# A change to a kernel

A Trainium2 kernel in raw Bass. Each change is traced through the code before it is run; then its result is given, and at the end why.

## The inputs

From the reference program:

~~~python
D_MODEL = 1024
BATCH = 1
SEQ = 256
DEPTH = 1
POOL_WIDTH = D_MODEL // 2
POOL_WINDOWS = (2, 4, 8, 16)
POOL_GROUPS = len(POOL_WINDOWS)
POOL_GC = POOL_WIDTH // POOL_GROUPS
HEAD_DIM = 64
ATTN_HEADS = (D_MODEL // 2) // HEAD_DIM
ATTN_WIDTH = ATTN_HEADS * HEAD_DIM
MOBA_BLOCK = 256
MOBA_TOPK = 3
QUERY_CHUNK = 64
ROPE_THETA = 500000.0
ROT_DIM = HEAD_DIM // 4
N_BRANCH = 2
IN_WIDTH = 2 * POOL_WIDTH + 4 * ATTN_WIDTH + N_BRANCH * D_MODEL
EPS = 1e-6
DEPTH_2 = 2
CHUNK = 64
Q_BLOCK = 128
N_HEADS_SB = 8
N_HEADS_DIFF = 4
N_HEADS_CHUNK = D_MODEL // HEAD_DIM
D_SB = N_HEADS_SB * HEAD_DIM
D_DIFF = N_HEADS_DIFF * 2 * HEAD_DIM
D_MIX = D_SB + D_DIFF
D_IN_EVEN = 3 * D_SB + 3 * D_DIFF
ROT_DIM_2 = HEAD_DIM // 4
LEFT_CHUNKS = 8
BAND = (LEFT_CHUNKS + 1) * CHUNK
REL_CLIP = 128
N_REL = 2 * REL_CLIP + 1
D_FF_DENSE = 2816
N_EXPERTS = 8
TOP_K = 2
D_FF_EXPERT = 3584
RMS_EPS = 1e-6
N_EVEN = (DEPTH_2 + 1) // 2
N_ODD = DEPTH_2 // 2
F32 = jnp.float32
DEPTH_3 = 2
def setup_inputs(seed=0):
    out = dict(first_inputs(seed))
    for name, value in second_inputs(seed + 1).items():
        if name != "x":
            out[name + "_2"] = value
    for name, value in third_inputs(seed + 2).items():
        if name != "x":
            out[name + "_3"] = value
    return out
def setup_inputs(seed=0):
    import zlib
    import numpy as np
    out = dict(_drawn_inputs(seed))
    spreads = {}
    factors = {'b_ada': 2.69,
     'ev_q_norm_2': 3.016,
     'od_attn_norm_2': 2.671,
     'od_q_norm_2': 3.609,
     'od_k_norm_2': 3.009,
     'nsa_pe_k_3': 64.0,
     'nsa_pe_v_3': 4.875,
     'norm_g_3': 3.029,
     'nsa_w_ck1_3': 4.294,
     'nsa_w_ck2_3': 4.076}
    for name, (base, spread) in spreads.items():
        noise = np.random.default_rng([zlib.crc32(name.encode()), seed]).standard_normal(out[name].shape)
        drawn = base * np.exp(spread * noise) if base else spread * noise
        out[name] = jnp.asarray(drawn.astype(out[name].dtype))
    for name, factor in factors.items():
        out[name] = (out[name] * factor).astype(out[name].dtype)
    return out
~~~

## The kernel

This version passes the check below. Parts that the changes do not touch are left out, as marked.

~~~python
from contextlib import ExitStack
import numpy as np
import concourse.bass as bass
from concourse import mybir
F32 = mybir.dt.float32
F32R = mybir.dt.float32r
BF16 = mybir.dt.bfloat16
I32 = mybir.dt.int32
ALU = mybir.AluOpType
ACT = mybir.ActivationFunctionType
AX = mybir.AxisListType
S = 256
TT = S // 128
D = 1024
KD = D // 128
# ... lines 16 to 23 left out
NEXP = 8
# ... lines 25 to 29 left out
CPAD = 32
# ... lines 31 to 56 left out
def shape_constants():
# ... lines 58 to 63 left out
    end = (np.arange(128) % CPAD) * 16 + 31
# ... lines 65 to 83 left out
def build(nc, t):
    ctx = ExitStack()
    with ctx:
# ... lines 87 to 90 left out
        X = sb("X", [128, TT, D])
        XTH = sb("XTH", [128, KD, S], F32R)
        XTL = sb("XTL", [128, KD, S], F32R)
        HTH = sb("HTH", [128, 4, S], F32R)
        HTL = sb("HTL", [128, 4, S], F32R)
        P = sb("P", [128, TT, 5120])
        QT = sb("QT", [128, 8, S])
        KT = sb("KT", [128, 8, S])
        O = sb("O", [128, TT, D])
# ... lines 100 to 116 left out
        stat = sb("stat", [128, 64])
# ... lines 118 to 122 left out
        bank = [ctx.enter_context(nc.psum_tensor(f"bank{b}", [128, 512], F32)) for b in range(8)]
        E = [scr[:, 384 * i:384 * i + 384] for i in range(3)]
        E_KEYS, E_COLS = KT[:, 4:6, :].rearrange("p a s -> p (a s)")[:, 0:384], P[:, 0, 512:896]
        PT = [scr[:, 1152:1536], scr[:, 1536:1920]]
        RW = scr[:, 0:KD * NEXP].rearrange("p (k e) -> p k e", e=NEXP)
# ... lines 128 to 141 left out
        def kcols(w, c0, n, k0=0, nk=KD):
# ... lines 143 to 153 left out
        in1_order = [1024, 1536, 2048, 0, 512, 2560, 3072, 3584, 4096, 4608]
# ... lines 155 to 188 left out
        NF = len(ff)
        c_gate, c_up, c_down = [None] * NF, [None] * NF, [None] * NF
        for f, (c0, n) in enumerate(ff):
# ... lines 192 to 195 left out
        c_in3 = [cols(w["od_w_qkv_2"], 512 * i, 512) for i in range(6)]
# ... lines 197 to 239 left out
        consumed = sem("consumed")
# ... lines 241 to 244 left out
        def beyond(n, count):
            end = n + 1
# ... lines 247 to 258 left out
        const_set = sem("const_set")
# ... lines 260 to 264 left out
        proj_act = sem("proj_act")
        tall_set, tall_turned = sem("tall_set"), sem("tall_turned")
        scored, maxed, exped, turned, copied, valued, grouped = (
            sem(x) for x in ("scored", "maxed", "exped", "turned", "copied", "valued", "grouped"))
        base = {"turn": 0, "turn_act": 0, "turn_dve": 0, "proj_act": 0, "unit": 0, "group": 0}
        class Transposes:
            def __init__(self, items, split=False, banks=(4, 5, 6, 7)):
                self.banks = banks
                self.items, self.n, self.split = items, -(-len(items) // 2), split
                self.b, self.ba, self.bd = base["turn"], base["turn_act"], base["turn_dve"]
                self.na = self.n if split else (self.n + 1) // 2
                self.nd = self.n if split else self.n // 2
                base["turn"] += self.n
                base["turn_act"] += self.na
                base["turn_dve"] += self.nd
            def pe(self, pe, ready=lambda i: None, first=0, end=None):
                for i in range(first, self.n if end is None else end):
                    ready(i)
                    if i >= 4 and self.split:
                        pe.wait_ge(turn_dve, self.bd + i - 3)
                    elif i >= 4:
                        pe.wait_ge(turn_dve if i % 2 else turn_act, (self.bd if i % 2 else self.ba) + (i - 4) // 2 + 1)
                    for j, (src, _, _) in enumerate(self.items[2 * i:2 * i + 2]):
                        for tt in range(TT):
                            last = nc.tensor.transpose(self.at(i)[:, j * S + tt * 128:j * S + tt * 128 + 128],
                                                       src(tt), ident[:, :])
                    last.then_inc(turn_ready, 1)
            def act(self, act, first=0, end=None):
                for i in range(first, self.n if end is None else end, 1 if self.split else 2):
                    act.wait_ge(turn_ready, self.b + i + 1)
                    for j, (_, dest, scale) in enumerate(self.items[2 * i:2 * i + 2]):
                        last = nc.scalar.activation(dest[0] if self.split else dest, self.at(i)[:, j * S:j * S + S],
                                                    ACT.Copy, scale=1.0 if scale is None else scale)
                    last.then_inc(turn_act, 1)
# ... lines 299 to 316 left out
            def wait(self, eng):
                eng.wait_ge(turn_act, self.ba + self.na)
                if self.nd:
                    eng.wait_ge(turn_dve, self.bd + self.nd)
            def wait_tiles(self, eng, n):
                eng.wait_ge(turn_dve, self.bd + -(-n // 2))
        class HeadTransposes:
            def __init__(self, queries, keys):
                self.groups = [(False, *q) for q in queries] + [(True, *k) for k in keys]
                self.n = len(self.groups)
                self.b, self.ba, self.bd = base["turn"], base["turn_act"], base["turn_dve"]
                self.na, self.nd = (self.n + 1) // 2, self.n // 2
                base["turn"] += self.n
                base["turn_act"] += self.na
                base["turn_dve"] += self.nd
            def pe(self, pe, first=0, end=None):
                for i in range(first, self.n if end is None else end):
                    key, srcs, _, _ = self.groups[i]
                    if i >= 4:
                        pe.wait_ge(turn_dve if i % 2 else turn_act, (self.bd if i % 2 else self.ba) + (i - 4) // 2 + 1)
                    for j, src in enumerate(srcs):
                        for tt in range(TT):
                            at_ = j * S + (1 - tt if key else tt) * 128
                            last = nc.tensor.transpose(bank[4 + i % 4][:, at_:at_ + 128], src(tt), ident[:, :])
                    last.then_inc(turn_ready, 1)
            def act(self, act, first=0, end=None):
                for i in range(first, self.n if end is None else end, 2):
                    key, _, dest, how = self.groups[i]
                    src = bank[4 + i % 4][:, :]
                    act.wait_ge(turn_ready, self.b + i + 1)
                    nc.scalar.activation(dest, src, ACT.Copy, scale=how).then_inc(turn_act, 1)
            def dve(self, dve, first=0, end=None):
                for i in range(first + 1, self.n if end is None else end, 2):
                    key, _, dest, how = self.groups[i]
                    src = bank[4 + i % 4][:, :]
                    dve.wait_ge(turn_ready, self.b + i + 1)
                    nc.vector.tensor_scalar(dest, src, how, None, ALU.mult).then_inc(turn_dve, 1)
            def wait(self, eng):
                eng.wait_ge(turn_act, self.ba + self.na)
                eng.wait_ge(turn_dve, self.bd + self.nd)
            def wait_queries(self, eng):
                eng.wait_ge(turn_act, self.ba + 2)
                eng.wait_ge(turn_dve, self.bd + 2)
        def three(out, x, wt, k, start, stop, check=False):
            nc.tensor.matmul(out, x[0], wt[0][:, k, :], start=start, stop=False, skip_group_check=check)
# ... lines 362 to 374 stand in the diff
                steps += [(c, part) for c in range(by_parts, len(self.jobs)) for part in range(len(self.jobs[c][0]))]
                for c, part in steps:
                    chunks, width, _, _ = self.jobs[c]
                    if part == 0 and c in beside:
                        beside[c]()
                    if part == 0 and c >= max(2, by_parts):
                        pe.wait_ge(proj_act, self.ba + c - 1)
# ... lines 382 to 385 left out
                    if c == self.narrow:
# ... lines 387 to 411 left out
            def turn_columns(self, pe, n):
                width = self.jobs[self.narrow][1]
                pe.wait_ge(tall_set, n)
                for tt in range(TT):
                    last = nc.tensor.transpose(self.narrow_tokens(tt), self.tall[:, tt * 128:tt * 128 + 128],
                                               ident[0:width, 0:width])
                last.then_inc(tall_turned, 1)
            def narrow_act(self, act, n):
                _, width, dest, func = self.jobs[self.narrow]
                act.wait_ge(tall_turned, n)
                for tt in range(TT):
                    last = nc.scalar.activation(dest(tt), self.narrow_tokens(tt), func,
                                                scale=stat[:, self.scale + tt:self.scale + tt + 1])
                last.then_inc(proj_act, 1)
            def act(self, act, beside={}, during={}):
                for c, (chunks, width, dest, func) in enumerate(self.jobs):
# ... lines 428 to 431 left out
                    if c == self.narrow:
                        nc.scalar.activation(self.tall, bank[2 * c % 4][0:width, 0:S], ACT.Copy).then_inc(tall_set, 1)
# ... lines 434 to 441 left out
            def dve(self, dve, beside={}, during={}):
                for c, (chunks, _, _, _) in enumerate(self.jobs):
                    split_until(dve, beyond(chunks[-1][0], SPLIT - 1))
                    if c in during:
                        during[c]()
                    if c in beside:
                        dve.wait_ge(proj_act, self.ba + c + 1)
                        beside[c]()
            def wait(self, eng):
                eng.wait_ge(proj_act, self.ba + len(self.jobs))
        class OutProduct:
            def __init__(self, chunks, lhs, outs=None, part_ps=None):
                self.chunks, self.lhs = chunks, lhs
                self.outs, self.part_ps = outs or (lambda half, tt: bank[2 * tt + half]), part_ps or out_ps
# ... lines 456 to 487 left out
            def wait(self, eng):
                used(eng, self.chunks[-1][0])
        class Attention:
            def __init__(self, units, dv, bias, finish, pe_mask=None, bias_ready=None, fourth=E_COLS, spare_ready=None):
                self.spare_ready = spare_ready
                self.units, self.dv, self.bias, self.finish = units, dv, bias, finish
                self.pe_mask, self.bias_ready = pe_mask, bias_ready
                self.E = E + [fourth]
                self.G = 512 // dv
                self.u, self.g = base["unit"], base["group"]
                base["unit"] += len(units)
                base["group"] += len(units) // self.G
            def score_bank(self, i):
                return bank[(2 if i // 2 == 1 else 4) + i % 2]
            def scores(self, pe, p):
# ... lines 503 to 518 left out
            def turn(self, pe, j):
                pe.wait_ge(exped, self.u + j + 1)
                if j >= 2:
                    pe.wait_ge(copied, self.u + j - 1)
                for c in range(3):
                    last = nc.tensor.transpose(bank[6 + j % 2][:, c * 128:c * 128 + 128],
                                               self.E[j % 4][:, c * 128:c * 128 + 128], ident[:, :])
                last.then_inc(turned, 1)
            def weigh(self, pe, j):
                g, uu = j // self.G, j % self.G
                pe.wait_ge(copied, self.u + j + 1)
                if uu == 0 and g >= 2:
                    pe.wait_ge(grouped, self.g + g - 1)
                v, p, o = self.units[j][2], PT[j % 2], slice(uu * self.dv, (uu + 1) * self.dv)
                nc.tensor.matmul(bank[g % 2 * 2][:, o], p[:, 0:128], v(0), start=True, stop=True,
                                 skip_group_check=True)
                nc.tensor.matmul(bank[g % 2 * 2 + 1][:, o], p[:, 128:256], v(1), start=True, stop=False,
# ... lines 536 to 557 stand in the diff
                        act.wait_ge(grouped, self.g + g - 1)
                    for t0, (a, n) in enumerate(((0, 128), (128, 256))):
                        e = self.E[i % 4][:, a:a + n]
                        last = nc.scalar.activation(e, e, ACT.Exp, bias=nmax[:, i % 4, t0:t0 + 1], scale=-1.0,
                                                    accum_out=rs[:, g % 2, t0, uu:uu + 1])
                    last.then_inc(exped, 1)
            def highest(self, dve, i):
                if self.bias_ready:
                    self.bias_ready(dve, i)
                dve.wait_ge(scored, self.u + i + 1)
                if i >= 4:
                    dve.wait_ge(turned, self.u + i - 3)
                for t0, (a, n) in enumerate(((0, 128), (128, 256))):
                    last = nc.vector.tensor_tensor_reduce(out=self.E[i % 4][:, a:a + n], in0=self.score_bank(i)[:, a:a + n],
                                                          in1=self.bias(i, t0), scale=1.0, scalar=3.0e38,
                                                          op0=ALU.add, op1=ALU.min,
                                                          accum_out=nmax[:, i % 4, t0:t0 + 1])
                last.then_inc(maxed, 1)
            def copy(self, dve, j):
                dve.wait_ge(turned, self.u + j + 1)
# ... lines 578 to 584 stand in the diff
                    p = (g + 1) * G // 2 + 2
                    due[p] = (g, (0,) if p < N - 2 else (0, 1))
                    if p < N - 2:
# ... lines 588 to 594 stand in the diff
                    for a in range(2):
                        if 1 <= p <= N:
                            self.copy(dve, 2 * (p - 1) + a)
                    if early and p == N:
                        early()
# ... lines 600 to 605 left out
            def wait(self, eng):
                eng.wait_ge(grouped, self.g + len(self.units) // self.G)
# ... lines 608 to 619 left out
        def head(h, first=0, key=None):
            rows = slice(64 * (h % 2), 64 * (h % 2) + 64)
            return QT[rows, first + h // 2, :], KT[rows, first + (h // 2 if key is None else key), :]
        def xt_dest(k):
            return XTH[:, k, :], XTL[:, k, :]
        def normed(gain, of=None):
            src = O if of is None else of
            return [(lambda tt, k=k: src[:, tt, k * 128:k * 128 + 128], xt_dest(k), gain and col(gain[0], gain[1] + k))
                    for k in range(KD)]
        xt = lambda kt, tt: (XTH[:, kt, tt * 128:tt * 128 + 128], XTL[:, kt, tt * 128:tt * 128 + 128])
        pcol = lambda c0, n: (lambda tt: P[:, tt, c0:c0 + n])
        ss_ready, ms_ready = sem("ss_ready"), sem("ms_ready")
        to_exp, exp_made, roped = sem("to_exp"), sem("exp_made"), sem("roped")
# ... lines 633 to 635 left out
        band_in, rel_in = sem("band_in"), sem("rel_in")
        ada_cols, ada_set, xn_set = sem("ada_cols"), sem("ada_set"), sem("xn_set")
# ... lines 638 to 644 stand in the diff
        BAND = O_FLAT[:, 0:1536].rearrange("p (g n) -> p g n", g=4)
        GRP = O_FLAT[:, 1536:2048].rearrange("p (g n) -> p g n", g=4)
        C = vec[:, VEC_ROWS["c"][0]:VEC_ROWS["c"][0] + 8]
        ADA_SUM = {(kind, h): P[:, i, 512 * h:512 * h + 512] for i, kind in enumerate(("scale", "shift")) for h in range(2)}
# ... lines 649 to 658 left out
        TY1 = Transposes([(lambda tt, g=g: P[:, tt, g * 128:g * 128 + 128], xt_dest(g), col("pool_scale", g))
# ... lines 660 to 675 left out
        def halves_out(chunks, scale=None):
# ... lines 677 to 680 left out
        def plain_finish(get):
            def finish(dve, g, tiles_):
# ... lines 683 to 685 left out
                if 1 in tiles_:
                    last.then_inc(grouped, 1)
# ... lines 688 to 701 left out
        A1 = Attention([(*head(h), values(2048 + 64 * h, 64)) for h in range(8)], 64, masked,
# ... lines 703 to 712 left out
        def diff_finish(dve, g, tiles_):
# ... lines 714 to 721 left out
            last.then_inc(grouped, 1)
            dve.wait_ge(grouped, A2.g + g + 1)
# ... lines 724 to 732 left out
        A2 = Attention([(*head(u, first=4), values(2560 + 128 * (u // 2), 128)) for u in range(8)], 128,
# ... lines 734 to 743 left out
        def gate_bank(f, tt):
            return bank[4 + 2 * tt] if f else bank[tt]
# ... lines 746 to 752 stand in the diff
        def rel_ready(dve, i):
            if i == 0:
                dve.wait_ge(rel_set, 4)
        A4 = Attention([(*head(h), values(2048 + 64 * h, 64)) for h in range(16)], 64, rel_bias,
                       plain_finish(lambda: A4), bias_ready=rel_ready)
        TO4, OUT4 = halves_out(c_out3)
# ... lines 759 to 761 left out
        rw_in, r_hi, r_lo, lg_sum, lg_out = (sem("router_" + x) for x in ("in", "hi", "lo", "sum", "out"))
        RH, RL = (x[:, 0, 0:KD * NEXP].rearrange("p (k e) -> p k e", e=NEXP) for x in (HTH, HTL))
# ... lines 764 to 812 left out
        T6 = Transposes(normed(("norm3", 0), X), split=True)
        FX = O[:, :, 768:784]
        FA = O[:, :, 784:800]
        FC = O[0:16, 0, 512:768]
        P6 = Project([(c_in4[0], 512, pcol(0, 512), ACT.Copy), (c_f, 16, lambda tt: FX[:, tt, :], ACT.Copy)]
                     + [(c_in4[i], 512, pcol(512 * i, 512), ACT.Copy) for i in range(1, 6)]
                     + [(c_z4[i], 512, pcol(3072 + 512 * i, 512), ACT.Silu) for i in range(2)], xt, scale=0,
                     narrow=1, tall=O[0:16, 1, 0:256])
        TQ6 = HeadTransposes(query_pairs(0, 8, 0, -0.125), key_pairs(1024, 8, 0))
# ... lines 822 to 834 left out
        def gate6(dve):
            dve.wait_ge(grouped, A6.g + 1)
            gate_half(dve, g6, 0)
        A6 = Attention([(*head(h), values(2048 + 64 * h, 64)) for h in range(16)], 64, c_bias,
                       plain_finish(lambda: A6), pe_mask=mask_past, bias_ready=c_ready)
        g6 = sem("g6")
        TO6, OUT6 = halves_out(c_out4)
        T7 = Transposes(normed(("norm3", 8), X), split=True)
        P7 = Project([(c_in5[i], 512, pcol(in5_order[i], 512), ACT.Copy) for i in range(5)]
                     + [(c_g5, 48, pcol(2560, 48), ACT.Sigmoid)]
                     + [(c_z5[i], 512, pcol(3072 + 512 * i, 512), ACT.Silu) for i in range(2)], xt, scale=0,
                     narrow=5, tall=scr[0:48, 1664:1920])
# ... lines 847 to 963 left out
        def roots(act, view):
            counts["act_root"] = counts.get("act_root", 0) + 1
            act.wait_ge(ss_ready, counts["act_root"])
            nc.scalar.activation(view, view, ACT.Sqrt).then_inc(ms_ready, 1)
# ... lines 968 to 982 left out
        def square(act, tt, src, col0=0, to=1):
# ... lines 984 to 991 left out
        def late_tiles(pe, seam, T):
            pe.wait_ge(x_half, 4 * seam + 3)
            return lambda: T.pe(pe, halves_ready(pe, seam), 2)
# ... lines 995 to 1001 left out
        def add_to_x(dve, seam, last_part, T, before=lambda: None, beside=lambda: None, outs=lambda half, tt: bank[2 * tt + half]):
# ... lines 1003 to 1035 left out
        def head_sums(dve, c0):
            for tt in range(TT):
                last = nc.vector.tensor_tensor(O[:, tt, :], P[:, tt, c0:c0 + D], P[:, tt, c0:c0 + D], ALU.mult)
            link(dve, last)
            for tt in range(TT):
                last = nc.vector.tensor_reduce(stat[:, 16 + 16 * tt:32 + 16 * tt],
                                               O[:, tt, :].rearrange("p (h d) -> p h d", d=DH), AX.X, ALU.add)
            link(dve, last)
            counts["root"] = counts.get("root", 0) + 1
            nc.vector.tensor_scalar(stat[:, 16:48], stat[:, 16:48], 1.0 / DH, EPS, ALU.mult, ALU.add).then_inc(ss_ready, 1)
        def head_norm(dve, c0, gains):
# ... lines 1047 to 1126 left out
        def _(sp):
# ... lines 1128 to 1149 left out
            gate, up, down = (t[n][0] for n in ("od_we_gate_2", "od_we_up_2", "od_we_down_2"))
# ... lines 1151 to 1188 left out
        def _(pool):
# ... lines 1190 to 1306 left out
            for h0 in (0, 8):
                if h0:
                    TQ6.wait(pool)
# ... lines 1310 to 1313 left out
            pool.wait_ge(g6, 2)
# ... lines 1315 to 1327 left out
        def _(act):
# ... lines 1329 to 1334 left out
            for tt in range(TT):
                nc.scalar.activation(XN[:, tt, :], X[:, tt, :], ACT.Copy, scale=stat[:, tt:tt + 1]).then_inc(xn_set, 1)
# ... lines 1337 to 1339 left out
            def x_columns(i):
                act.wait_ge(turn_ready, T1.b + i + 1)
# ... lines 1342 to 1354 left out
            for k in range(4):
                nc.scalar.activation(ADA_PARTS[:, k, :], slot_ap(beside_sum[0], 4, 512)[:, k, :], ACT.Copy,
# ... lines 1357 to 1361 left out
            act.wait_ge(gate_zero, 1)
# ... lines 1363 to 1370 stand in the diff
            UP1.splits(act)
            AUP1.splits(act)
            act.wait_ge(gate_ps, 1)
            for half_ in range(2):
                nc.scalar.activation(GATE[:, 512 * half_:512 * half_ + 512], bank[half_][:, :], ACT.Copy).then_inc(gate_set, 1)
# ... lines 1376 to 1413 left out
            def first_logs():
                act.wait_ge(roped, 2)
# ... lines 1416 to 1433 left out
            for g in range(2):
                act.wait_ge(grouped, A2.g + g + 1)
# ... lines 1436 to 1446 left out
            with nc.allow_non_contiguous_dma(reason="eight columns"):
                act.dma_start(RW[:, :, :], t["od_router_2"][0].rearrange("(k p) e -> p k e", p=128)).then_inc(rw_in, 16)
# ... lines 1449 to 1455 left out
            for f, (c0, n) in enumerate(ff):
# ... lines 1457 to 1465 left out
                for tt in range(TT):
                    last = nc.scalar.activation(HTH[:, 0:n // 128, tt * 128:tt * 128 + 128],
                                                bank[5 + 2 * tt][:, 0:n].rearrange("p (k s) -> p k s", s=128), ACT.Copy)
                last.then_inc(ffn_Th, 1)
            DOWN[-1].splits(act)
# ... lines 1471 to 1481 stand in the diff
            OUT4[0].splits(act)
# ... lines 1483 to 1486 left out
            nc.scalar.activation(LGT, bank[0][0:NEXP, 0:S], ACT.Copy).then_inc(lg_out, 1)
            roots(act, stat[:, 0:2])
# ... lines 1489 to 1495 left out
            with act.Fori(0, tiles) as w:
                def hidden_hi(f):
                    act.wait_ge(m_T, w * CF + (f + 1))
                    nc.scalar.activation(MHT[f % 2][0], bank[4 + f % 2][:, :], ACT.Copy).then_inc(m_Th, 1)
# ... lines 1500 to 1520 left out
                nc.scalar.activation(MY[:, 0:512], bank[6][:, :], ACT.Copy, scale=MG).then_inc(m_ya, 1)
                moe_hi(act, w, [MOE_CHUNKS + 2])
            next_split[act.engine] = N0 + SPLIT
            norm_act(act, 4, T6)
            roots(act, stat[:, 0:2])
            scaled(act, "act_root")
            def forget():
                act.wait_ge(f_in, 1)
                link_act(act, nc.scalar.activation(FA, FX, ACT.Abs))
# ... lines 1530 to 1537 stand in the diff
            for i in range(2):
                OUT6[i].splits(act)
            norm_act(act, 5, T7)
            roots(act, stat[:, 0:2])
            scaled(act, "act_root")
            def block_hi(i, j):
# ... lines 1544 to 1546 left out
                nc.scalar.activation(XBH, block_tiles(i, j), ACT.Copy).then_inc(c_hi, 1)
# ... lines 1548 to 1550 left out
            def hidden_copy(i):
                act.wait_ge(c_hT, i + 1)
                nc.scalar.activation(CHT[i], bank[6 + i][:, 0:256], ACT.Copy).then_inc(c_hTh, 1)
# ... lines 1554 to 1584 left out
            nc.scalar.activation(X[:, 1, 0:512], O[:, 1, 0:512], ACT.Copy, scale=stat[:, 1:2]).then_inc(x_done, 1)
        @block.vector
        def _(dve):
            dve.wait_ge(vec_ready, 1)
            link(dve, nc.vector.tensor_copy(vec[:, 0:NVEC_IN], bank[7][:, 0:NVEC_IN]))
            dve.sem_inc(vec_set, 1)
            split_until(dve, 1)
            dve.wait_ge(ada_in, 16 * TT)
            dve.sem_inc(x_ready, TT)
# ... lines 1594 to 1599 left out
            for h in range(2):
# ... lines 1601 to 1616 left out
                for i in range(2 * h, 2 * h + 2):
                    dve.wait_ge(turn_act, T1.ba + i + 1)
# ... lines 1619 to 1629 left out
            def keys1():
                rope(dve, P[:, :, 1536:2048], cos0, sin0, 8, TT)
                dve.sem_inc(roped, 1)
            def pooled():
# ... lines 1634 to 1637 left out
                last.then_inc(d_copied, 1)
# ... lines 1639 to 1665 left out
                        link(dve, last)
                last.then_inc(cs_ang, 1)
# ... lines 1668 to 1675 stand in the diff
            TA1.dve(dve)
            for s, (stage, c0) in enumerate(((UP1, 3072), (AUP1, 4096))):
                stage.splits(dve)
                for i, (half, tt) in enumerate(PARTS):
# ... lines 1680 to 1683 left out
                    m = P[:, tt, c0 + half * 512:c0 + half * 512 + 512]
# ... lines 1685 to 1738 left out
            def rotate_heads():
# ... lines 1740 to 1742 left out
                dve.sem_inc(roped, 1)
# ... lines 1744 to 1757 left out
            dve.sem_inc(o2, 1)
# ... lines 1759 to 1765 left out
            for f, (c0, n) in enumerate(ff):
# ... lines 1767 to 1778 left out
                                                   bank[5 + 2 * tt][:, 0:n].rearrange("p (k s) -> p k s", s=128),
                                                   hi_part.bitcast(F32), ALU.subtract)
# ... lines 1781 to 1795 stand in the diff
            TO4[1].dve(dve)
            OUT4[0].splits(dve)
# ... lines 1798 to 1817 left out
            dve.sem_inc(picked, 1)
# ... lines 1819 to 1905 left out
            add_to_x(dve, 4, lambda: dve.wait_ge(m_s, 1), T6)
            rms(dve)
            def forget_in():
# ... lines 1909 to 1911 left out
            def forget():
                dve.wait_ge(f_ln, 1)
                nc.vector.scalar_tensor_tensor(out=FX, in0=FX, scalar=0.0, in1=FA, op0=ALU.min,
                                               op1=ALU.subtract).then_inc(f_log, 1)
# ... lines 1916 to 1925 stand in the diff
            TO6[1].dve(dve)
# ... lines 1927 to 1939 left out
            def blocks(i, groups):
# ... lines 1941 to 1953 left out
                if groups[-1] == 3:
                    dve.wait_ge(c_A, 4 * i + 4)
                    dve.sem_inc(c_full, 1)
# ... lines 1957 to 1959 left out
            def doubled():
                twice([(1024, lambda tt: O[:, tt, 0:512]), (1280, lambda tt: O[:, tt, 512:1024])]).then_inc(roped, 1)
# ... lines 1962 to 1966 left out
            def value_blocks():
                rope(dve, P[:, :, 512:1024], cos0, sin0, 8, TT)
                dve.sem_inc(roped, 1)
# ... lines 1970 to 2067 left out
        def _(pe):
            pe.wait_ge(vec_in, 16)
            pe.wait_ge(const_set, N_CONST)
# ... lines 2071 to 2088 left out
            T1.pe(pe, lambda i: pe.wait_ge(vec_set, 2) if i == 3 else None)
# ... lines 2090 to 2093 left out
            def other_columns():
                T1.wait_tiles(pe, 4)
            def last_columns():
# ... lines 2097 to 2101 left out
            def heads1():
                pe.wait_ge(roped, 1)
                pe.wait_ge(proj_act, P1.ba + 3)
                TQ1.pe(pe)
            def differences():
                pe.wait_ge(band_in, 32)
                pe.wait_ge(proj_act, P1.ba + 4)
                TQ1.wait(pe)
# ... lines 2110 to 2116 left out
            def mixed_groups():
                pe.wait_ge(d_copied, 1)
                for tt in range(TT):
                    for g in range(4):
                        last = nc.tensor.matmul(bank[6 + tt][:, g * 128:g * 128 + 128],
# ... lines 2122 to 2132 stand in the diff
                TA1.pe(pe)
            UP1.pe(pe, operand=TY1, closes=True, late=attended, other_tokens=lambda: A1.wait(pe))
# ... lines 2135 to 2145 left out
            OUT1.pe(pe, operand=TM1, closes=True, between=early_tiles(pe, 0, T2), late=lambda: TM1.pe(pe, merged_ready, 2))
            def heads2():
                pe.wait_ge(proj_act, P2.ba + 4)
# ... lines 2149 to 2163 left out
            def first_sticks():
                TS2.wait(pe)
                stick_scores(range(4))
                pe.wait_ge(proj_act, P2.ba + 5)
# ... lines 2168 to 2191 left out
            pe.wait_ge(roped, 2)
# ... lines 2193 to 2229 left out
            for f, (c0, n) in enumerate(ff):
# ... lines 2231 to 2237 left out
                if f >= 1:
                    DOWN[f - 1].pe(pe, first=f == 1, last_=False,
                                   late=(lambda: turn_hidden_tiles(NF - 1)) if f == NF - 1 else None)
                if 0 < f < NF - 1:
# ... lines 2242 to 2253 stand in the diff
            late5 = late_tiles(pe, 3, T5)
            pe.wait_ge(r_lo, 1)
            pe.wait_ge(const_set, 11)
            for kt in range(KD):
# ... lines 2258 to 2261 left out
                for j, (r, x) in enumerate(((RH, XTH), (RL, XTH), (RH, XTL))):
# ... lines 2263 to 2345 left out
            late6 = late_tiles(pe, 4, T6)
            def forget_sums():
# ... lines 2348 to 2355 left out
            def queries6():
                pe.wait_ge(f_cc, 1)
                pe.wait_ge(proj_act, P6.ba + 3)
                TQ6.pe(pe, 0, 4)
# ... lines 2360 to 2376 stand in the diff
                        at_n = (n % 2) * S + tt * 128
                        last = nc.tensor.transpose(bank[4 + n // 2][:, at_n:at_n + 128], twice_o(n)(tt), ident[:, :])
# ... lines 2379 to 2389 left out
            def turn_hidden(i):
                pe.wait_ge(c_s, i + 1)
                pe.wait_ge(turn_dve if i else turn_act, TQ7.bd + 2 if i else TQ7.ba + 2)
# ... lines 2393 to 2395 left out
            def second_layer(i):
                pe.wait_ge(c_hTh, i + 1)
                wt = take(pe, c_ck2[i])
                for k in range(2):
                    for part in wt:
                        last = nc.tensor.matmul(bank[6 + i][:, 256:256 + DH], CHT[i][:, k * 128:k * 128 + 128],
                                                part[:, k, :].bitcast(F32), start=k == 0 and part is wt[0],
# ... lines 2403 to 2409 stand in the diff
            def turn_compressed():
                pe.wait_ge(c_roped, 1)
                nc.tensor.transpose(bank[6][:, 0:128], KCN.rearrange("p a d -> p (a d)"), ident[:, :]).then_inc(c_kT, 1)
            def compressed_scores():
                pe.wait_ge(c_kTc, 1)
                pe.wait_ge(c_s, 2)
                TQ7.wait_queries(pe)
                for tt in range(TT):
                    out = bank[4 + tt][:, :].rearrange("p (q r g c) -> p r g q c", q=2, r=2, g=4)
                    for g in range(4):
                        for r in range(2):
                            last = nc.tensor.matmul(out[:, r, g], QT[:, 2 * g + r, tt * 128:tt * 128 + 128], KCT[:, g, :, :],
                                                    start=True, stop=True, skip_group_check=True)
                    last.then_inc(q_s, 1)
            def turn_weights():
# ... lines 2425 to 2430 left out
            P7.pe(pe, T7, {2: raw_blocks, 3: lambda: first_layer_part(0, 0), (3, 1): lambda: first_layer_part(0, 1),
# ... lines 2432 to 2439 stand in the diff
                pe.wait_ge(proj_act, P7.ba + 7 + tt)
# ... lines 2441 to 2444 left out
            P7.wait(pe)
            TQ7.wait(pe)
            A7.pe(pe, lambda a: (pe.wait_ge(g7, 1), TO7[0].pe(pe, first=a, end=a + 1)))
            TO7[0].wait(pe)
            OUT7[0].pe(pe, last_=False, late=lambda: (pe.wait_ge(g7, 2), TO7[1].pe(pe)))
            OUT7[1].pe(pe, first=False, operand=TO7[1], closes=True)
# ... lines 2451 to 2474 left out
~~~

## The check

Each version is built for the chip and then run in the instruction-level simulator with its race detector on. The run must end, and the outputs must be finite and agree with the reference within bounds. A version can fail by a data race, a semaphore race, a deadlock, NaN or inf, wrong values, a read of memory that it has not written, or a refusal by the build. The simulator fills memory that was never written with NaN and refuses most reads of bytes that still belong to an earlier tile.

## Change 1, to the kernel above

~~~diff
--- before.py
+++ after.py
@@ -362,13 +362,13 @@
             nc.tensor.matmul(out, x[0], wt[1][:, k, :], start=False, stop=False, skip_group_check=check)
             return nc.tensor.matmul(out, x[1], wt[0][:, k, :], start=False, stop=stop, skip_group_check=check)
         class Project:
-            def __init__(self, jobs, lhs, scale=None, narrow=None, tall=None, by_parts=0):
-                self.jobs, self.lhs, self.scale, self.by_parts = jobs, lhs, scale, by_parts
+            def __init__(self, jobs, lhs, scale=None, narrow=None, tall=None, by_parts=0, shift=0):
+                self.jobs, self.lhs, self.scale, self.by_parts, self.shift = jobs, lhs, scale, by_parts, shift
                 self.narrow, self.tall = narrow, tall
                 self.ba = base["proj_act"]
                 base["proj_act"] += len(jobs)
             def out(self, c, tt):
-                return bank[4 + tt if c == 2 and self.by_parts == 3 else (2 * c + tt) % 4]
+                return bank[4 + tt if c == 2 and self.by_parts == 3 else (2 * (c + self.shift) + tt) % 4]
             def pe(self, pe, operand, beside={}, late=None):
                 by_parts = self.by_parts
                 steps = [(c, part) for part in range(2) for c in range(by_parts)]
@@ -536,22 +536,27 @@
                                  skip_group_check=True)
                 nc.tensor.matmul(bank[g % 2 * 2 + 1][:, o], p[:, 256:384], v(0), start=False, stop=True,
                                  skip_group_check=True).then_inc(valued, 1)
-            def pe(self, pe, early=None, first=0):
+            def pe(self, pe, early=None, first=0, entered=None, ended=None, soon=0):
                 N = len(self.units) // 2
                 for p in range(N + 2):
+                    if entered and p == 1:
+                        entered()
                     if first <= p < N:
                         self.scores(pe, p)
+                    if ended and p == 2:
+                        ended()
                     for a in range(2):
                         if 1 <= p <= N:
                             self.turn(pe, 2 * (p - 1) + a)
                         if p >= 2:
                             self.weigh(pe, 2 * (p - 2) + a)
-                        if early and (p, a) in ((N, 1), (N + 1, 0)):
-                            if p == N:
+                        step = 2 * (p - N) + a - 1 + soon
+                        if early and step in (0, 1):
+                            if step == 0:
                                 pe.wait_ge(maxed, self.u + 2 * N)
-                            early(1 - a)
-            def act(self, act):
-                for i in range(len(self.units)):
+                            early(step)
+            def act(self, act, first=0, end=None):
+                for i in range(first, len(self.units) if end is None else end):
                     g, uu = i // self.G, i % self.G
                     act.wait_ge(maxed, self.u + i + 1)
                     if uu == 0 and g >= 2:
@@ -578,7 +583,7 @@
                 if j >= 2:
                     dve.wait_ge(valued, self.u + j - 1)
                 nc.vector.tensor_copy(PT[j % 2], bank[6 + j % 2][:, 0:384]).then_inc(copied, 1)
-            def dve(self, dve, early=None, gate=None):
+            def dve(self, dve, early=None, gate=None, first=0):
                 N, G = len(self.units) // 2, self.G
                 due = {}
                 for g in range(len(self.units) // G):
@@ -588,7 +593,7 @@
                         due[p + 1] = (g, (1,))
                 for p in range(N + 3):
                     for a in range(2):
-                        if p < N:
+                        if first <= p < N:
                             self.highest(dve, 2 * p + a)
                     if gate and p == N:
                         gate()
@@ -638,7 +643,7 @@
         gate_ready, gate_ps, gate_set = sem("gate_ready"), sem("gate_ps"), sem("gate_set")
         T1 = Transposes([(lambda tt, k=k: XN[:, tt, k * 128:k * 128 + 128], xt_dest(k), None) for k in range(KD)], split=True)
         P1 = Project([(c_in1[i], 512, pcol(in1_order[i], 512), {512: ACT.Silu, 2560: ACT.Silu}.get(in1_order[i], ACT.Copy)
-                       if in1_order[i] < 3072 else ACT.Sigmoid) for i in range(10)], xt, by_parts=3)
+                       if in1_order[i] < 3072 else ACT.Sigmoid) for i in range(10)], xt, by_parts=3, shift=1)
         TQ1 = HeadTransposes(query_pairs(1024, 4, 0, -0.125), key_pairs(1536, 4, 0))
         d_made, d_copied, y_made, y_gated = sem("d_made"), sem("d_copied"), sem("y_made"), sem("y_gated")
         O_FLAT = O[:, :, :].rearrange("p t n -> p (t n)")
@@ -746,7 +751,7 @@
         def up_bank(f, tt):
             return bank[5 + 2 * tt] if f else bank[2 + tt]
         T4 = Transposes(normed(("od_attn", 0), X), split=True)
-        P4 = Project([(c_in3[i], 512, pcol(512 * i, 512), ACT.Copy) for i in range(6)], xt, scale=0)
+        P4 = Project([(c_in3[i], 512, pcol(512 * i, 512), ACT.Copy) for i in range(6)], xt, scale=0, shift=1)
         TQ4 = HeadTransposes(query_pairs(0, 8, 0, -0.125), key_pairs(1024, 8, 0))
         def rel_bias(i, t0):
             return P[:, i // 8, 3072 + 256 * (i % 8):3072 + 256 * (i % 8) + 128 * (1 + t0)]
@@ -1363,8 +1368,8 @@
             act.dma_start(ADA_GATE[0:1, :], t["b_ada"][:, 2 * D:3 * D]).then_inc(gate_bias, 16)
             act.dma_start(BAND, t["band"]).then_inc(band_in, 16)
             act.dma_start(GRP, t["w_pool_grp"][0].rearrange("g c d -> c g d")).then_inc(band_in, 16)
-            P1.act(act, {3: lambda: TQ1.act(act)})
-            A1.act(act)
+            P1.act(act, {3: lambda: TQ1.act(act)}, {9: lambda: A1.act(act, 0, 2)})
+            A1.act(act, 2)
             TY1.act(act)
             TA1.act(act)
             act.dma_start(GAIN, t["g_final"].partition_broadcast(128)).then_inc(gfin_in, 16)
@@ -1471,11 +1476,13 @@
             norm_act(act, 2, T4)
             roots(act, stat[:, 0:2])
             scaled(act, "act_root")
-            P4.act(act, {2: lambda: roots(act, stat[:, 16:48]), 4: lambda: roots(act, stat[:, 16:48])})
-            TQ4.act(act)
-            act.wait_ge(rw_in, 16)
-            nc.scalar.activation(RH, RW[:, :, :], ACT.Copy).then_inc(r_hi, 1)
-            A4.act(act)
+            def keys4():
+                TQ4.act(act, 4)
+                act.wait_ge(rw_in, 16)
+                nc.scalar.activation(RH, RW[:, :, :], ACT.Copy).then_inc(r_hi, 1)
+            P4.act(act, {2: lambda: roots(act, stat[:, 16:48]), 4: keys4},
+                   {4: lambda: (roots(act, stat[:, 16:48]), TQ4.act(act, 0, 4)), 5: lambda: A4.act(act, 0, 2)})
+            A4.act(act, 2)
             TO4[0].act(act)
             split_until(act, c_out3[2][0] + 1)
             TO4[1].act(act)
@@ -1530,8 +1537,8 @@
                 link_act(act, nc.scalar.activation(FA, FA, ACT.Exp, scale=-1.0))
                 nc.scalar.activation(FA, FA, ACT.Ln, bias=1.0).then_inc(f_ln, 1)
             P6.act(act, {2: forget, 4: lambda: TQ6.act(act, 0, 4), 5: lambda: TQ6.act(act, 4)},
-                   {2: lambda: P6.narrow_act(act, 1)})
-            A6.act(act)
+                   {2: lambda: P6.narrow_act(act, 1), 8: lambda: A6.act(act, 0, 2)})
+            A6.act(act, 2)
             TO6[0].act(act)
             split_until(act, c_out4[2][0] + 1)
             TO6[1].act(act)
@@ -1668,8 +1675,10 @@
             P1.dve(dve, {0: lambda: rope(dve, P[:, :, 1024:1536], cos0, sin0, 8, TT), 1: keys1,
                          3: lambda: TQ1.dve(dve), 5: pooled, 6: angles, 7: pool_gated})
             dve.sem_inc(gate_ready, 1)
+            for i in range(2):
+                A1.highest(dve, i)
             P1.wait(dve)
-            A1.dve(dve, lambda: TY1.dve(dve))
+            A1.dve(dve, lambda: TY1.dve(dve), first=1)
             A1.wait(dve)
             last = nc.vector.tensor_tensor(O[:, :, 0:512], O[:, :, 0:512], P[:, :, 2560:3072], ALU.mult)
             last.then_inc(gated1, 1)
@@ -1781,15 +1790,19 @@
                 last.then_inc(ffn_Tl, 1)
             add_product(dve, 2, DOWN[-1], T4)
             rms(dve)
-            P4.dve(dve, {1: lambda: head_sums(dve, 0), 2: lambda: head_norm(dve, 0, [(0, 16, "od_q")]),
-                         3: lambda: head_sums(dve, 1024), 4: lambda: head_norm(dve, 1024, [(0, 16, "od_k")])})
-            dve.sem_inc(roped, 1)
-            P4.wait(dve)
-            TQ4.dve(dve)
+            def heads4(c0, name):
+                head_norm(dve, c0, [(0, 16, name)])
+                dve.sem_inc(roped, 1)
+            P4.dve(dve, {1: lambda: head_sums(dve, 0), 2: lambda: heads4(0, "od_q"), 3: lambda: head_sums(dve, 1024),
+                         4: lambda: TQ4.dve(dve, 4)},
+                   {4: lambda: (TQ4.dve(dve, 0, 4), heads4(1024, "od_k"))})
             dve.wait_ge(r_hi, 1)
             nc.vector.tensor_tensor(RL, RW[:, :, :], RH.bitcast(F32), ALU.subtract).then_inc(r_lo, 1)
             dve.wait_ge(r_lo, 1)
-            A4.dve(dve, lambda: TO4[0].dve(dve))
+            for i in range(2):
+                A4.highest(dve, i)
+            P4.wait(dve)
+            A4.dve(dve, lambda: TO4[0].dve(dve), first=1)
             A4.wait(dve)
             nc.vector.memset(stat[:, 60:61], 0.0).then_inc(p_free, 1)
             split_until(dve, c_out3[2][0] + 1)
@@ -1916,10 +1929,12 @@
             def forget_sums():
                 dve.wait_ge(f_c, 1)
                 nc.vector.tensor_copy(FC, bank[4][0:16, 0:S]).then_inc(f_cc, 1)
-                TQ6.dve(dve, 0, 4)
-            P6.dve(dve, {1: forget_in, 2: forget, 4: forget_sums, 5: lambda: TQ6.dve(dve, 4)})
+            P6.dve(dve, {1: forget_in, 2: forget, 4: lambda: TQ6.dve(dve, 0, 4), 5: lambda: TQ6.dve(dve, 4)},
+                   {4: forget_sums})
+            for i in range(2):
+                A6.highest(dve, i)
             P6.wait(dve)
-            A6.dve(dve, lambda: TO6[0].dve(dve), lambda: gate6(dve))
+            A6.dve(dve, lambda: TO6[0].dve(dve), lambda: gate6(dve), 1)
             A6.wait(dve)
             gate_half(dve, g6, 1)
             split_until(dve, c_out4[2][0] + 1)
@@ -2122,11 +2137,14 @@
                                                 scr[:, 256 * g + 128 * tt:256 * g + 128 * tt + 128], GRP[:, g, :], start=True,
                                                 stop=True, skip_group_check=True)
                 last.then_inc(y_made, 1)
-            P1.pe(pe, T1, {2: other_columns, (2, 0, 1): last_columns, 4: heads1, 6: differences, 8: mixed_groups})
-            P1.wait(pe)
-            TQ1.wait(pe)
+            def first_scores1():
+                TQ1.wait(pe)
+                pe.wait_ge(d_copied, 1)
+                A1.scores(pe, 0)
+            P1.pe(pe, T1, {2: other_columns, (2, 0, 1): last_columns, 4: heads1, 6: differences, 8: mixed_groups, (9, 1, 0): first_scores1})
             pe.wait_ge(y_gated, 1)
-            A1.pe(pe, lambda a: TY1.pe(pe, first=a, end=a + 1))
+            A1.pe(pe, lambda a: TY1.pe(pe, first=a, end=a + 1), first=1,
+                  entered=lambda: pe.wait_ge(proj_act, P1.ba + 9), ended=lambda: P1.wait(pe))
             def attended():
                 pe.wait_ge(gated1, 1)
                 TY1.wait(pe)
@@ -2242,12 +2260,18 @@
                     turn_hidden_tiles(f)
             pe.wait_ge(ffn_Tl, NF)
             DOWN[-1].pe(pe, first=False, closes=True, between=early_tiles(pe, 2, T4))
-            P4.pe(pe, T4, late=late_tiles(pe, 2, T4))
-            P4.wait(pe)
-            pe.wait_ge(roped, 3)
-            TQ4.pe(pe)
-            TQ4.wait(pe)
-            A4.pe(pe, lambda a: (pe.wait_ge(grouped, A4.g + 1), TO4[0].pe(pe, first=a, end=a + 1)))
+            def queries4():
+                pe.wait_ge(roped, 3)
+                TQ4.pe(pe, 0, 4)
+            def keys4():
+                pe.wait_ge(roped, 4)
+                TQ4.pe(pe, 4)
+            def first_scores4():
+                TQ4.wait(pe)
+                A4.scores(pe, 0)
+            P4.pe(pe, T4, {(4, 1): queries4, (5, 0, 1): keys4, (5, 1, 0): first_scores4}, late=late_tiles(pe, 2, T4))
+            A4.pe(pe, lambda a: (pe.wait_ge(grouped, A4.g + 1), TO4[0].pe(pe, first=a, end=a + 1)), first=1,
+                  entered=lambda: pe.wait_ge(proj_act, P4.ba + 5), ended=lambda: P4.wait(pe), soon=1)
             TO4[0].wait(pe)
             OUT4[0].pe(pe, last_=False, late=lambda: (A4.wait(pe), TO4[1].pe(pe)))
             OUT4[1].pe(pe, first=False, operand=TO4[1], closes=True, between=early_tiles(pe, 3, T5))
@@ -2360,17 +2384,19 @@
             def keys6():
                 pe.wait_ge(proj_act, P6.ba + 5)
                 TQ6.pe(pe, 4)
-            P6.pe(pe, T6, {(2, 1): lambda: P6.turn_columns(pe, 1), 4: forget_sums, 5: queries6, 6: keys6}, late6)
-            P6.wait(pe)
-            TQ6.wait(pe)
-            pe.wait_ge(const_set, 11)
-            A6.pe(pe, lambda a: (pe.wait_ge(g6, 1), TO6[0].pe(pe, first=a, end=a + 1)))
+            def first_scores6():
+                TQ6.wait(pe)
+                pe.wait_ge(const_set, 11)
+                A6.scores(pe, 0)
+            P6.pe(pe, T6, {(2, 1): lambda: P6.turn_columns(pe, 1), 4: forget_sums, 5: queries6, 6: keys6, (8, 1, 0): first_scores6}, late6)
+            A6.pe(pe, lambda a: (pe.wait_ge(g6, 1), TO6[0].pe(pe, first=a, end=a + 1)), first=1,
+                  entered=lambda: pe.wait_ge(proj_act, P6.ba + 8), ended=lambda: P6.wait(pe))
             TO6[0].wait(pe)
             OUT6[0].pe(pe, last_=False, late=lambda: (pe.wait_ge(g6, 2), TO6[1].pe(pe)))
             OUT6[1].pe(pe, first=False, operand=TO6[1], closes=True, between=early_tiles(pe, 5, T7))
             late7 = late_tiles(pe, 5, T7)
             def raw_blocks():
-                pe.wait_ge(roped, 4)
+                pe.wait_ge(roped, 5)
                 T7.wait(pe)
                 for n in range(8):
                     for tt in range(TT):
@@ -2403,7 +2429,7 @@
                                                 stop=k == 1 and part is wt[1], skip_group_check=True)
                 last.then_inc(consumed, 1)
             def turn_queries():
-                pe.wait_ge(roped, 5)
+                pe.wait_ge(roped, 6)
                 pe.wait_ge(c_s, 1)
                 pe.wait_ge(c_full, 2)
                 TQ7.pe(pe, 0, 4)
@@ -2432,8 +2458,8 @@
                            4: turn_queries, (4, 1): lambda: (turn_hidden(0), first_layer_part(1, 0)),
                            5: lambda: (second_layer(0), first_layer_part(1, 1)),
                            6: lambda: (turn_hidden(1), turn_compressed()),
-                           (6, 1): lambda: (P7.turn_columns(pe, 2), compressed_scores(), second_layer(1)), (7, 1): turn_weights}, late7)
-            pe.wait_ge(roped, 6)
+                           (6, 1): lambda: (P7.turn_columns(pe, 2), compressed_scores(), second_layer(1)), (7, 1, 1): turn_weights}, late7)
+            pe.wait_ge(roped, 7)
             pe.wait_ge(q_Tc, 2)
             TQ7.pe(pe, 4)
             for tt in range(TT):
~~~

### Trace

1. The hunks, in diff order.
- `Project` gains `shift`. `out` becomes `(2 * (c + self.shift) + tt) % 4`, which selects PSUM banks 0–3.
- `Attention.pe`, `.act` and `.dve` gain `first`, `end`, `entered`, `ended` and `soon`. These touch banks 0–7 and `scored/maxed/exped`.
- P1 and P4 get `shift=1`.
- ACT runs `A1/A4/A6.act(act, 0, 2)` inside the last job. TQ4 is divided into queries and keys, and `r_hi` moves.
- DVE calls `highest` for units 0 and 1 before `P.wait`. `heads4` increments `roped` twice, and `forget_sums` moves to `during`.
- PE issues scores of pair 0 inside job 9, 5 or 8, before part 1. `roped` waits 4, 5, 6 become 5, 6, 7. `turn_weights` moves to `(7, 1, 1)`.

2. Early step arithmetic. With `soon=0`, `step = 2*(p-N)+a-1` gives 0 at (N,1) and 1 at (N+1,0), the same calls as `early(1 - a)`. With `soon=1` (A4, N=8) they fall at (8,0) and (8,1). At (8,0), PE waits `maxed` = u+16 and `grouped` = A4.g+1. Group 0 has G=8, so `due` p = 4+2 = 6 on DVE, and it needs `weigh(7)`, issued by PE at p=5. DVE reaches p=6 without anything from PE p=8. No cycle.

3. Attention banks against the last project job. `score_bank` gives 4, 5 for units 0–1, banks 2, 3 for units 2–3, then 4, 5. P1 job 9 shifted uses 2*10%4 = 0, 1 and job 8 uses 2, 3. `entered` waits `P1.ba + 9`, so jobs 0–8 are evacuated before p=1 writes banks 2, 3. `ended` waits all ten before the first `weigh` writes banks 0, 1. P4: job 5 is 12%4 = 0, 1, job 4 is 2, 3, and `entered` waits ba+5. P6 without shift: job 8 is 0, 1, job 7 is 2, 3, and it waits ba+8. All three close on `entered`/`ended`.

4. Reuse inside shifted P1. Jobs 0, 1, 2 take banks 2/3, 0/1, 4/5. Job 3 takes 0/1 and waits ba+2, so job 1 is out. Job 4 takes 2/3 and waits ba+3. `pe.wait_ge(proj_act, self.ba + c - 1)` closes it.

5. `roped` count. keys1 makes 1, `rotate_heads` 2, `heads4("od_q")` 3, `heads4("od_k")` 4, `doubled` 5, `value_blocks` 6, and the next 7. PE waits 3 and 4 in P4 and then 5, 6, 7. The printed waits agree with the printed order; any wait in left-out lines cannot be counted.

6. Deadlock in P4? PE at (4,1) waits `roped` 3: DVE at beside 2 needs `proj_act` ba+3 and ACT's root at beside 2. PE reached job 4 after ba+3, so this is met. PE then turns query groups 0–3 into banks 4–7 without a wait. ACT at during 4 takes the key root, whose `ss_ready` comes from DVE beside 3, then evacuates groups 0 and 2. DVE during 4 evacuates groups 1 and 3, then normalises keys, and `roped` becomes 4. PE at (5,0,1) turns keys. `TQ4.wait` needs ACT `keys4` and DVE beside 4, the latter after ba+5, which ACT gives at job 4. ACT during 5 waits `maxed`, which DVE gives after `scored` from PE (5,1,0). Each link points backward; no cycle in the printed lines.

7. Is RW overwritten early? RW is scr columns 0–63, and E[0] is scr 0–383. DVE waits `r_hi` (ACT read done), makes RL, waits `r_lo`, then calls `A4.highest(dve, 0)`. Closed. In A1, `highest` follows `pool_gated` on DVE, and PE waits `d_copied` before writing banks 4, 5 and `y_gated` before `turn` writes 6, 7.

8. A6: PE waits `TQ6.wait` and `const_set` 11 before scores. `forget_sums` on DVE at during 4 needs PE's job-4 call, and PE's `queries6` at job 5 waits `f_cc`. Closed.

9. The start of shifted P4. What held its first banks? `DOWN[-1]` leaves its parts by the default `bank[2 * tt + half]`: (half 0, tt 0) in 0, (0,1) in 2, (1,0) in 1, (1,1) in 3. DVE adds them to X. PE's guard before P4 is `pe.wait_ge(x_half, 4 * seam + 3)` with seam 2, so it waits for 11, while all four parts would be 12.
The returned lambda, which turns tiles from 2 on under `halves_ready`, runs later inside P4. `early_tiles` turns the first tile groups of T4, k 0–3, which need half 0 of both token tiles. So half 0 is done first and the last part is half 1; (1,1) is the natural last, which is bank 3. In token-major order it would be bank 3 too.

10. With shift 0, job 0 wrote banks 0 and 1, precisely the two that a count of three frees together with bank 2. With shift 1, `out(0,0)` = bank 2 and `out(0,1)` = bank (2+1)%4 = 3. Part 0 (k 0–3) only needs the early tiles, so it can start before `late`. Its matmul with `start` for tt 1 then writes bank 3 while DVE may still be reading bank 3 for the fourth part.

11. Does another wait order it? For job 0, `c >= max(2, by_parts)` is false, so no `proj_act` wait applies. The operand's wait on T4's early tiles reaches DVE through `turn_dve`. It would cover the fourth add only if DVE turned those tiles after that add. The bodies of `add_product`, `add_to_x` and the middle of `Project.pe` are left out, so this cannot be settled.
A guard at +3, distinct from +4, is sensible if the fourth add may still be outstanding. The Trainium skill's PSUM page says a TensorE write and a VectorE read of one bank and quadrant at once collide, and that nothing arbitrates. Both accesses span all 128 partitions.

12. P1 has no preceding OutProduct seam, P6 and P7 are unshifted, so bank 3 is at issue only at P4. Moving `turn_weights` from `(7, 1)` to `(7, 1, 1)` delays it by one token tile of job 7; its body is left out, and nothing printed faults it.

13. Weighing. The attention overlap, counts and wait chains close. The remaining fault is the P4 shift against a guard fitted to banks 0 and 1: PE writes bank 3 with only three of four parts known to be consumed. It rests on the hidden DVE order, but the printed constant 3 points to it. The forecast is a race on PSUM bank 3 at the start of P4.

Verdict before the run: it fails with a data race (chance of passing: 39 in 100).

### Result

The version failed with a data race.

~~~text
PsumBankConflict: PSUM bank conflict (core 0): PE WRITE(bank3) and the earlier DVE READ(bank3) both use PSUM bank 3, partitions 0-31, and nothing orders them: the earlier instruction is DVE instruction #447 and engine PE is only synchronized with DVE instructions through #444.
Prior Instruction I-3600 : DVE TensorTensor wait:S[consumed]>=77 out=[dt.float32@X_set+1536:[[2048, 128], [1, 512]]] in=[dt.float32@bank3_set:[[512, 128], [1, 512]], dt.float32@X_set+1536:[[2048, 128], [1, 512]]] op=AluOpType.add  update:S[norm_half]++1
Current Instruction I-7729 :  PE Matmult out=[dt.float32@bank3_set:[[512, 128], [1, 512]]] in=[dt.float32r@WH_set+4096:[[6144, 128], [1, 512]], dt.float32r@XTH_set+128:[[2048, 128], [1, 128]]] start_tensor_calc=True stop_tensor_calc=False tile_size=(128, 128) tile_position=(0, 0) 
~~~

## Trying a fix

Steps 9 to 11 located it: I-7729 opens bank 3 for job 0, token tile 1, while PE knows DVE only through #444; add #447, into `X_set+1536`, is the fourth part. T4's late transposes read those X bytes, so they must precede job 0.

~~~diff
--- before.py
+++ after.py
@@ -2270,5 +2270,6 @@
                 TQ4.wait(pe)
                 A4.scores(pe, 0)
-            P4.pe(pe, T4, {(4, 1): queries4, (5, 0, 1): keys4, (5, 1, 0): first_scores4}, late=late_tiles(pe, 2, T4))
+            late_tiles(pe, 2, T4)()
+            P4.pe(pe, T4, {(4, 1): queries4, (5, 0, 1): keys4, (5, 1, 0): first_scores4}, late=lambda: None)
             A4.pe(pe, lambda a: (pe.wait_ge(grouped, A4.g + 1), TO4[0].pe(pe, first=a, end=a + 1)), first=1,
                   entered=lambda: pe.wait_ge(proj_act, P4.ba + 5), ended=lambda: P4.wait(pe), soon=1)
~~~

T4's groups 2 and 3 read half 1 of both token tiles of X, so their readiness wait must already cover add #447; run before job 0, it also orders bank 3. The shift stays. Groups 2 and 3 go to banks 6 and 7 earlier, after `ffn_Tl`, which likely frees them. The no-op `late` keeps the hidden branch of `Project.pe`. The main risk is a later fault in P4's new overlap or in the left-out `roped` waits. Chance of passing: 77 in 100.

The patched version passed the check.

The run confirms that ordering the late transposes ahead of job 0 closes the bank 3 conflict, and no later fault shows; a chip was not tried. That they "must precede job 0" is too strong: any wait covering the fourth add before tile 1 would do. The patch therefore adds more order than needed, giving up the start of job 0's part 0 ahead of T4's late tiles. The shift stays. That `ffn_Tl` frees banks 6 and 7, and how the hidden branch treats `late`, were guesses at left-out lines.

## Why change 1 failed

The rule is that of the PSUM page of the Trainium skill: a TensorE write and a VectorE read of one bank and quadrant at once collide, without arbitration. By that page such a collision raises `PSUM_COLLISION`, and the colliding read mostly returns wrong data. Before the change the count of three sufficed for job 0, since unshifted it took only banks 0 and 1, whose parts had already been added to X.

The trace in hindsight. The forecast was right. Steps 9 to 11 decided it: bank 3, the count of three, job 0 without a `proj_act` wait. Step 11 left open whether `turn_dve` covers the fourth add, since `add_product` and part of `Project.pe` are left out; the message settles that it does not.

Step 12 holds as far as the run shows: the patched version keeps `shift=1` on both P1 and P4 and adds order only at P4, though "P1 has no preceding OutProduct seam" rests partly on left-out lines. Step 5 rested partly on left-out `roped` lines.

To carry over. When a product's PSUM banks are rotated, recheck the first write to each bank against the last earlier access to that bank by another engine, since a guard that counts one part short may free only the banks that were written first before.
